# A change to a kernel

A Trainium2 kernel in Tile. Each change is traced through the code before it is run; then its result is given, and at the end why.

## The inputs

From the reference program:

~~~python
D_MODEL = 1024
BATCH = 1
SEQ = 1024
DEPTH = 1
DEC_BATCH = 1
DEC_SEQ = 256
PAST_LEN = 128
GDN_HEADS = 4
GDN_DK = 128
GDN_DV = 128
CONV_WIDTH = 5
CONV_PAD = CONV_WIDTH // 2
CHUNK = 64
DIFF_HEADS = 4
DIFF_DQK = 64
DIFF_DV = 2 * DIFF_DQK
ROPE_THETA = 500000.0
ROPE_DIM = DIFF_DQK // 4
Q_BLOCK = 128
D_FF = int(math.ceil(8 * D_MODEL / 3 / 256)) * 256
ALPHA = (2 * DEPTH) ** 0.25
INIT_BETA = (8 * DEPTH) ** -0.25
GDN_CONV_CH = 2 * GDN_HEADS * GDN_DK + GDN_HEADS * GDN_DV
GDN_Z = GDN_HEADS * GDN_DV
GDN_GATES = 4 * GDN_HEADS
DIFF_QK = DIFF_HEADS * 2 * DIFF_DQK
DIFF_VW = DIFF_HEADS * DIFF_DV
IN_COLS = GDN_CONV_CH + GDN_Z + GDN_GATES + 2 * DIFF_QK + DIFF_VW
MIX_WIDTH = GDN_HEADS * GDN_DV + DIFF_HEADS * DIFF_DV
kernel_name = "hymba_gdn_diffattn_deepnorm_encoder"
_first_inputs = setup_inputs
_narrow_inputs = setup_inputs
~~~

The reference program's inputs, by name, type and shape:

~~~text
x_prompt: float32 [1, 1024, 1024]
x_sample: float32 [1, 256, 1024]
w_in: float32 [1, 1024, 3600]
conv_w: float32 [1, 5, 1536]
a_log: float32 [1, 2, 4]
dt_bias: float32 [1, 2, 4]
gdn_norm_g: float32 [1, 128]
lam_qk: float32 [1, 4, 64]
diff_norm_g: float32 [1, 128]
w_out: float32 [1, 1024, 1024]
ln1_g: float32 [1, 1024]
ln1_b: float32 [1, 1024]
w_gate_up: float32 [1, 1024, 5632]
w_down: float32 [1, 2816, 1024]
ln2_g: float32 [1, 1024]
ln2_b: float32 [1, 1024]
~~~

## The kernel

This version passes the check below. Parts that the changes do not touch are left out, as marked.

~~~python
import math
from contextlib import ExitStack, nullcontext
import concourse.bass as bass
import concourse.tile as tile
from concourse import mybir
from concourse._compat import with_exitstack
F32 = mybir.dt.float32
F32R = mybir.dt.float32r
AF = mybir.ActivationFunctionType
ALU = mybir.AluOpType
AX = mybir.AxisListType
PSUM = bass.MemoryType.PSUM
DRAM = bass.MemoryType.DRAM
P = 128
DM = 1024
KT = DM // P
FF = 2816
NFF = FF // P
H = 4
TOK = (256, 1024)
NT = (2, 8)
ALPHA = 2.0 ** 0.25
LAM_INIT = 0.8 - 0.6 * math.exp(-0.3 * 0)
C_Z, C_G, C_DQ, C_DK, C_DV = 1536, 2048, 2064, 2576, 3088
DEEP = 2
AHEAD = 3
ORDER = ((1, 0), (0, None), (1, 1), (1, 2), (1, 3))
# ... lines 28 to 40 left out
def f32(ap):
    return ap.bitcast(F32)
# ... lines 43 to 59 left out
    with k.tc.tile_pool(name="id_tmp", bufs=1) as tp:
# ... lines 61 to 79 left out
    with k.tc.tile_pool(name="ld_small", bufs=1, side="right") as tp:
# ... lines 81 to 84 left out
        ps = k.pg.tile([P, 512], F32, tag="gp", name="cw_ps")
# ... lines 86 to 99 left out
        pr = tp.tile([P, 2, 64], F32, name="lpr")
        lv = lq.rearrange("p (a b c) -> p a b c", a=2, b=2)
        nc.vector.tensor_tensor(out=pr, in0=lv[:, :, 0, :], in1=lv[:, :, 1, :], op=ALU.mult)
        sm = tp.tile([P, 2], F32, name="lsm")
# ... lines 104 to 121 left out
                ps = k.pt.tile([P, 512], F32, tag="tp", name="xps")
# ... lines 123 to 142 left out
    W = []
# ... lines 144 to 154 left out
        for hi, lo, consume in W:
            ps = k.pm.tile([P, 512], F32, tag="mm", name="dps")
# ... lines 157 to 163 left out
    W = []
# ... lines 165 to 173 left out
        hi = wp.tile([P, KT, 272], F32R, tag=f"nhi{part}", name="nhi")
        lo = wp.tile([P, KT, 272], F32R, tag=f"nlo{part}", name="nlo")
# ... lines 176 to 184 left out
        hi, lo, n = W[part]
# ... lines 186 to 189 left out
            ps = k.pm.tile([P, 512], F32, tag="mm", name="nps")
# ... lines 191 to 200 left out
    nc, V, A = k.nc, k.nc.vector, k.nc.scalar
# ... lines 202 to 209 left out
    A.activation(G.beta, xb, AF.Exp, scale=-1.0)
    V.tensor_scalar(out=G.beta, in0=G.beta, scalar1=1.0, scalar2=None, op0=ALU.add)
    V.reciprocal(out=G.beta, in_=G.beta)
    G.nbeta = t("nbeta", ap)
    V.tensor_scalar(out=G.nbeta, in0=G.beta, scalar1=-1.0, scalar2=None, op0=ALU.mult)
    y, a, s, s2, pl = t("gy"), t("ga"), t("gs"), t("gs2"), t("gpl")
    nt = NT[si]
    V.tensor_tensor(out=y.rearrange("p (a b) -> p a b", a=8), in0=xg,
                    in1=k.dtb.unsqueeze(2).to_broadcast([P, 8, nt]), op=ALU.add)
    V.scalar_tensor_tensor(out=a, in0=y, scalar=-1.0, in1=y, op0=ALU.mult, op1=ALU.max)
    A.activation(a, a, AF.Exp, scale=-1.0)
    V.tensor_scalar(out=s, in0=a, scalar1=2.0, scalar2=None, op0=ALU.add)
    V.reciprocal(out=s, in_=s)
    V.tensor_tensor(out=s, in0=s, in1=a, op=ALU.mult)
    V.tensor_tensor(out=s2, in0=s, in1=s, op=ALU.mult)
    V.tensor_scalar(out=pl, in0=s2, scalar1=2.0 / 19, scalar2=2.0 / 17, op0=ALU.mult, op1=ALU.add)
    for d in (15, 13, 11, 9, 7, 5, 3, 1):
        V.tensor_tensor(out=pl, in0=pl, in1=s2, op=ALU.mult)
        V.tensor_scalar(out=pl, in0=pl, scalar1=2.0 / d, scalar2=None, op0=ALU.add)
    V.tensor_tensor(out=pl, in0=pl, in1=s, op=ALU.mult)
    g = t("g")
    V.scalar_tensor_tensor(out=g, in0=y, scalar=0.0, in1=pl, op0=ALU.max, op1=ALU.add)
    gv = g.rearrange("p (a b) -> p a b", a=8)
    V.tensor_tensor(out=gv, in0=gv, in1=k.nea.unsqueeze(2).to_broadcast([P, 8, nt]), op=ALU.mult)
    ps = k.pg.tile([P, 512], F32, tag="gp", name="gcps")
# ... lines 235 to 240 left out
    pt = k.pg.tile([P, 512], F32, tag="gp", name="gcT_ps")
# ... lines 242 to 246 left out
    V.tensor_tensor(out=G.ekd, in0=ps[:, n8:2 * n8], in1=gc, op=ALU.subtract)
    A.activation(G.ekd, G.ekd, AF.Exp)
    V.tensor_tensor(out=G.ekd[:, 0:h8], in0=G.ekd[:, 0:h8], in1=G.nbeta[:, 0:h8], op=ALU.mult)
    A.activation(G.egt, ps[:, n8:2 * n8], AF.Exp)
    A.activation(G.egc, gc, AF.Exp)
    V.tensor_scalar(out=G.negc, in0=G.egc, scalar1=-1.0, scalar2=None, op0=ALU.mult)
    return G
def rsqrt_small(k, x, n, pool, tag):
    nc, V = k.nc, k.nc.vector
# ... lines 256 to 258 left out
    V.scalar_tensor_tensor(out=t, in0=r, scalar=-0.5, in1=r, op0=ALU.mult, op1=ALU.mult)
    V.tensor_tensor(out=t, in0=t, in1=x, op=ALU.mult)
    V.scalar_tensor_tensor(out=r, in0=t, scalar=1.5, in1=r, op0=ALU.add, op1=ALU.mult)
    return r
def conv_silu(k, si, role, vh, pad):
    nc, V = k.nc, k.nc.vector
# ... lines 265 to 271 left out
        V.tensor_scalar(out=out, in0=pad[:, so:so + n], scalar1=k.cw[:, ti:ti + 1], scalar2=None, op0=ALU.mult)
# ... lines 273 to 277 left out
def prep_front(k, si, vh, c3, G, N, flag, room):
    nc, V, A, PO = k.nc, k.nc.vector, k.nc.scalar, k.nc.gpsimd
    gp = k.gp1
    raw = gp.tile([P, 2, 8, P], F32, tag="raw", name="raw")
    ss = gp.tile([P, 2, 8], F32, tag="ss", name="ss")
# ... lines 283 to 285 left out
            ps = k.pt.tile([P, 512], F32, tag="tp", name="nat_ps")
# ... lines 287 to 295 left out
        sq = gp.tile([P, 8, P], F32, tag="kq", name="sq")
        for role in range(2):
            A.activation(sq[:, 4 * role:4 * role + 4], raw[:, role, u0:u0 + 4], AF.Square)
        V.tensor_reduce(out=ss[:, :, u0:u0 + 4], in_=sq.rearrange("p (a b) c -> p a b c", a=2), op=ALU.add, axis=AX.X)
        yield
    flag.done = True
    sf = ss.rearrange("p a b -> p (a b)")
    V.tensor_scalar(out=sf, in0=sf, scalar1=1e-6, scalar2=None, op0=ALU.add)
    rs = rsqrt_small(k, sf, 16, gp, "l2")
    V.tensor_scalar(out=rs[:, 0:8], in0=rs[:, 0:8], scalar1=P ** -0.5, scalar2=None, op0=ALU.mult)
    rv = raw.rearrange("p a b c -> p (a b) c")
    V.tensor_tensor(out=rv, in0=rv, in1=rs.unsqueeze(2).to_broadcast([P, 16, P]), op=ALU.mult)
# ... lines 308 to 314 left out
def prep_group(k, si, vh, g, raw, G, N):
    nc, V, A, PO = k.nc, k.nc.vector, k.nc.scalar, k.nc.gpsimd
    rec = k.S.rec[si][vh][g]
    u0 = 4 * g
    gp = k.gp1
# ... lines 320 to 325 left out
        ps = k.pt.tile([P, 512], F32, tag="tp", name="t_ps")
# ... lines 327 to 335 left out
        PO.affine_select(out=e, in_=src, compare_op=ALU.is_ge, fill=-30000.0 * scale, base=0,
                         pattern=[[0, 4], [sign, P]], channel_multiplier=-sign)
        A.activation(e, e, AF.Exp, scale=scale)
    e_f, e_n = cumulated(0, "e_f"), cumulated(1, "e_n")
    yield
    V.tensor_tensor(out=e_f, in0=e_f, in1=bc(G.gc, 0), op=ALU.subtract)
    decay(e_f, e_f, 1.0, 1)
    PO.tensor_tensor(out=e_f, in0=e_f, in1=bc(G.nbeta, 0), op=ALU.mult)
# ... lines 344 to 346 left out
        ps = k.pg.tile([P, 512], F32, tag="gp", name="kq_ps")
# ... lines 348 to 353 left out
    V.tensor_tensor(out=e_n, in0=e_n, in1=bc(G.gc, 1), op=ALU.subtract)
# ... lines 355 to 358 left out
        V.tensor_tensor(out=N[d][:, u0:u0 + 4, :], in0=KQ[:, :, 0, :], in1=e, op=ALU.mult)
# ... lines 360 to 365 left out
        V.tensor_tensor(out=e, in0=KQ[:, :, 1, :], in1=e, op=ALU.mult)
# ... lines 367 to 370 left out
    PO.tensor_tensor(out=e_n, in0=e_n, in1=bc(G.nbeta, 1), op=ALU.mult)
# ... lines 372 to 375 left out
        PO.tensor_tensor(out=kd, in0=raw[:, 1, u0:u0 + 4], in1=bc(G.ekd, d), op=ALU.mult)
        nc.sync.dma_start(out=rec[:, :, 2 + 6 * d, :], in_=kd)
    yield
def invert_blocks(k, si, vh):
    nc, V, PO = k.nc, k.nc.vector, k.nc.gpsimd
# ... lines 381 to 383 left out
    U, tmp, T, R = k.Ub, k.itmp, k.iT, k.iR
    def prod(n0, n1, n2, i0, i1, o):
        tv = view(tmp, 0, [[n1 * n2, n0], [n2, n1], [1, n2]])
        V.tensor_tensor(out=tv, in0=view(*i0), in1=view(*i1), op=ALU.mult)
        V.tensor_reduce(out=view(*o), in_=tv, op=ALU.add, axis=AX.X)
    yield
    V.tensor_copy(view(U, 1, [[66, 16]]), view(Wb, 1, [[66, 16]]))
    for s in (2, 4):
        M = 16 // s
        for step in range(2):
            src, so = (Wb, s) if step == 0 else (U, 0)
# ... lines 395 to 418 left out
    nc, V, U = k.nc, k.nc.vector, k.Ub
# ... lines 420 to 431 left out
def invert_levels(k, si, vh, N, G):
    nc, V, A, PO = k.nc, k.nc.vector, k.nc.scalar, k.nc.gpsimd
# ... lines 434 to 436 left out
    lo, up = slice(0, 64), slice(64, 128)
# ... lines 438 to 444 left out
    ps = k.pi.tile([P, 512], F32, tag="inv", name="inv_ps")
    for x, y in ((0, 1), (2, 3)):
        for d in range(2):
            U, D = k.UD[d]
# ... lines 449 to 452 left out
    ps = k.pi.tile([P, 512], F32, tag="inv", name="inv_ps")
    out = []
    for d in range(2):
        U, D = k.UD[d]
# ... lines 457 to 466 left out
    for d in range(2):
        U, D = k.UD[d]
        ps = k.pi.tile([P, 512], F32, tag="inv", name="inv_ps")
# ... lines 470 to 472 left out
    ps = k.pi.tile([P, 512], F32, tag="inv", name="inv_ps")
    U, D = k.UD[0]
# ... lines 475 to 480 left out
    PO.tensor_tensor(out=Db, in0=Db, in1=G.nbeta[:, off:off + 8].unsqueeze(2).to_broadcast([P, 8, P]), op=ALU.mult)
    for g in range(2):
        for d, res in ((0, U), (1, Db)):
# ... lines 484 to 486 left out
    for _ in range(n):
# ... lines 488 to 492 left out
def phase_a(k):
    nc, tc = k.nc, k.tc
    with ExitStack() as es:
        pool = lambda name, bufs, **kw: es.enter_context(tc.tile_pool(name=name, bufs=bufs, **kw))
        k.pt = pool("pt", 2, space=PSUM)
# ... lines 498 to 504 left out
        with tc.tile_pool(name="a_tmp", bufs=1) as tp:
            setup_masks(k, tp)
            gates = [tp.tile([P, 16, NT[si]], F32, name=f"gates{si}") for si in range(2)]
            with tc.tile_pool(name="wnat", bufs=1) as wn, tc.tile_pool(name="a_stg", bufs=2) as stg, \
                    tc.tile_pool(name="a_xs", bufs=4) as xs:
                ahead = [load_x(k, xs, 1, c) for c in range(XA)]
                W = load_nat(k, wn)
# ... lines 512 to 541 left out
        def stage_of(line, nxt, sooner=0):
# ... lines 543 to 548 left out
            if line and not line[0][0] and (nxt is None or not nxt):
                _, rest = line.pop(0)
# ... lines 551 to 573 left out
        def stage(dst):
            def put(si, o, n, ps):
                st = k.wp.tile([P, 512], F32, tag="st", name="st")
                nc.scalar.copy(st[:, :n], ps)
                nc.scalar.dma_start(out=dst(si)[:, o:o + n], in_=st[:, :n])
            return put
        def putz(h):
            def put(si, o, n, ps):
                st = k.wp.tile([P, 512], F32, tag="st", name="zst")
                nc.scalar.activation(st[:, :n], ps, AF.Silu)
                nc.scalar.dma_start(out=k.S.zs[si][h][:, o:o + n], in_=st[:, :n])
# ... lines 585 to 593 left out
        for h in range(H):
            c3 = []
            for role in range(3):
                to_scratch = stage(lambda si, role=role, h=h: k.S.qs[role][:, h])
                pad = pads[(3 * h + role) % 2]
                def put(si, o, n, ps):
                    if si == 1:
                        nc.scalar.copy(pad[:, 2 + o:2 + o + n], ps)
                        if o:
                            wait(flag)
                            c3.append(conv_silu(k, 1, role, h, pad))
                    else:
                        to_scratch(si, o, n, ps)
# ... lines 607 to 660 left out
def attn_load(k, a):
    nc, V, A = k.nc, k.nc.vector, k.nc.scalar
    si, h = a.si, a.h
    def rows(t0, m):
        raw = k.ar.tile([P, 1024], F32, tag="araw", name="araw")
        if si == 1:
            src = k.S.dqk[1][t0 + h, 64 * m:64 * m + 64, :]
            nc.sync.dma_start(out=raw, in_=src.unsqueeze(0).to_broadcast([2, 64, 1024]))
        else:
            src = k.S.dqk[0][t0:t0 + H, 64 * m:64 * m + 64, :].rearrange("h p n -> p h n")
# ... lines 671 to 695 left out
    a.ss = k.asm.tile([P, 8], F32, tag="ass", name="ass")
    a.s0 = k.asm.tile([P, 8], F32, tag="as0", name="as0")
def attn_scores(k, a, i, on_v):
# ... lines 699 to 702 left out
    pr = []
    st = k.asm.tile([P, 4], F32, tag="ast", name="ast")
# ... lines 705 to 736 left out
def attn_out(k, a, qp, tt):
# ... lines 738 to 745 left out
    for j in range(2):
        sq = k.asq.tile([P, P], F32, tag="asq", name="asq")
# ... lines 748 to 768 left out
def attn_run(k, gens, advance):
    hs = [attn_new(k, i % 2, *o) for i, o in enumerate(ORDER)]
# ... lines 771 to 789 left out
    ready = [scores(j) for j in range(DEEP)]
    pend = []
    tt = None
    todo = 0.0
    for j, (a, i) in enumerate(tiles):
# ... lines 795 to 802 left out
        if i % 2 == 0:
            tt = k.ab.tile([P, 8, 256], F32, tag="tt", name="tt")
# ... lines 805 to 826 left out
def chain(k, si, hs):
# ... lines 828 to 830 left out
    ch = [(h, d) for h in hs for d in range(2)]
    tag = f"S{hs[0]}"
    S = k.cs.tile([P, 4, P], F32, tag=tag, name="S")
# ... lines 834 to 836 left out
    nxt = [chain_load(k, si, ch, 0, p) for p in range(2)]
    for step in range(nt):
# ... lines 839 to 845 left out
        up = cs[0] < cs[1]
        o4 = acc[:, :, min(cs):max(cs) + 1:max(cs) - min(cs), :]
        at = [2 * (j // 2) + (j % 2 if up else 1 - j % 2) for j in range(4)]
        if step:
            if step < nt - 1:
                S2 = k.cs.tile([P, 4, P], F32, tag=tag, name="S")
# ... lines 852 to 871 left out
        ps = k.pt.tile([P, 512], F32, tag="tp", name="vn_ps")
# ... lines 873 to 875 left out
        A.copy(vn, ps.rearrange("p (a b) -> p a b", a=4))
        if step + 1 < nt:
            nxt[0] = chain_load(k, si, ch, step + 1, 0)
        yield
        if step < nt - 1:
            ps = k.pt.tile([P, 512], F32, tag="tp", name="ds_ps")
            for j in range(4):
                nc.tensor.matmul(j4(ps, j), lhsT=cur[j][5], rhs=vn[:, j, :], start=True, stop=True)
            if step:
                V.tensor_tensor(out=S2, in0=S2, in1=ps.rearrange("p (a b) -> p a b", a=4), op=ALU.subtract)
                S = S2
            else:
                A.activation(S, ps.rearrange("p (a b) -> p a b", a=4), AF.Copy, scale=-1.0)
        ps = k.pt.tile([P, 512], F32, tag="tp", name="at_ps")
# ... lines 890 to 894 left out
        else:
            V.tensor_tensor(out=o4, in0=o4, in1=pv, op=ALU.subtract)
        if step + 1 < nt:
            nxt[1] = chain_load(k, si, ch, step + 1, 1)
        yield
    for h in hs:
        yield from chain_finish(k, si, h, oacc[h])
def chain_finish(k, si, h, o):
    nc, V, A = k.nc, k.nc.vector, k.nc.scalar
    n, nt = TOK[si], NT[si]
    sq = k.cf.tile([P, 1024], F32, tag="csq", name="csq")[:, :n]
    z = k.cf.tile([P, 1024], F32, tag="cz", name="cz")[:, :n]
    nc.sync.dma_start(out=z, in_=k.S.zs[si][h])
    sv = sq.rearrange("p (a b) -> p a b", b=P)
    A.activation(sv, o, AF.Square)
    ss = k.cf.tile([P, 8], F32, tag="css", name="css")[:, :nt]
    V.tensor_reduce(out=ss, in_=sv, op=ALU.add, axis=AX.X)
    V.tensor_scalar(out=ss, in0=ss, scalar1=1.0 / P, scalar2=1e-6, op0=ALU.mult, op1=ALU.add)
    r = rsqrt_small(k, ss, nt, k.cf, "crms")
    k.nc.gpsimd.tensor_tensor(out=o, in0=o, in1=r.unsqueeze(2).to_broadcast([P, nt, P]), op=ALU.mult)
    yield
    for bo, w in blocks(n):
        ps = k.pt.tile([P, 512], F32, tag="tp", name="ot_ps")
# ... lines 918 to 920 left out
        yield
    nc.sync.dma_start(out=k.S.oT[si][h], in_=z)
def phase_b(k, right):
    nc, tc = k.nc, k.tc
    with ExitStack() as es, ExitStack() as ec:
        pool = lambda name, bufs, **kw: es.enter_context(tc.tile_pool(name=name, bufs=bufs, **kw))
        k.pS = pool("b_pS", 2, space=PSUM)
        k.pt = pool("b_pt", 4, space=PSUM)
# ... lines 929 to 937 left out
        rpool = lambda name, bufs: ec.enter_context(tc.tile_pool(name=name, bufs=bufs, side="right"))
        k.cf, k.co, k.ct, k.cs, k.cl = (rpool("b_c" + n, m) for n, m in (("f", 1), ("o", 2), ("t", 2), ("s", 2), ("l", 12)))
        def thread(hs):
            for _ in range(STAG * hs[0] // 2):
                yield
            for si in (1, 0):
                yield from chain(k, si, hs)
        threads = [[thread((0, 1))], [thread((2, 3))]]
        gens = []
        def weights():
            ec.close()
            yield from load_wout(k, right)
        tail = [weights()]
        def advance(i):
            if threads[i]:
                run_all(threads[i])
            elif i == 0 and not threads[1]:
# ... lines 955 to 961 left out
def ln_load(k, g, b, tiles):
    for t, src in zip(tiles, (g, b)):
        k.nc.sync.dma_start(out=t, in_=src[0].partition_broadcast(P))
    return tiles
def layer_norm(k, t, gb, pool, dst, share=False):
    nc, V = k.nc, k.nc.vector
    st = pool.tile([P, 2, 6], F32, tag="lst", name="lst")
    for i in range(2):
        V.bn_stats(out=st[:, i, :], in_=t[:, 512 * i:512 * i + 512])
    mv = pool.tile([P, 2], F32, tag="lmv", name="lmv")
    V.bn_aggr(out=mv, in_=st)
    va = pool.tile([P, 1], F32, tag="lva", name="lva")
    V.tensor_scalar(out=va, in0=mv[:, 1:2], scalar1=1e-5, scalar2=None, op0=ALU.add)
    V.scalar_tensor_tensor(out=t, in0=t, scalar=mv[:, 0:1], in1=gb[0], op0=ALU.subtract, op1=ALU.mult)
    r = rsqrt_small(k, va, 1, pool, "ln")
    if share:
        nc.scalar.activation(t, t, AF.Copy, scale=r)
        parts = ((nc.gpsimd, 0, 512), (V, 512, 1024)) if share == 2 else ((nc.gpsimd, 0, 1024),)
        for e, a, b in parts:
            e.tensor_tensor(out=t[:, a:b], in0=t[:, a:b], in1=gb[1][:, a:b], op=ALU.add)
            nc.sync.dma_start(out=dst[:, a:b], in_=t[:, a:b])
    else:
        for h in (slice(0, 512), slice(512, 1024)):
            V.scalar_tensor_tensor(out=t[:, h], in0=t[:, h], scalar=r, in1=gb[1][:, h], op0=ALU.mult, op1=ALU.add)
            nc.sync.dma_start(out=dst[:, h], in_=t[:, h])
def load_wout(k, right):
    pool = right.enter_context(k.tc.tile_pool(name="wout", bufs=1, side="right"))
    wv = k.w_out[0].rearrange("(k p) f -> p k f", p=P)
    k.woh = pool.tile([P, KT, DM], F32R, name="woh")
    k.wol = pool.tile([P, KT, DM], F32R, name="wol")
    for i in range(KT):
        raw = k.ar.tile([P, DM], F32, tag="araw", name="worw")
        k.nc.sync.dma_start(out=raw, in_=wv[:, i, :])
        k.nc.scalar.copy(k.woh[:, i, :], raw)
        k.nc.vector.tensor_tensor(out=k.wol[:, i, :], in0=raw, in1=f32(k.woh[:, i, :]), op=ALU.subtract)
        yield
def phase_c(k):
    nc, tc, V, A = k.nc, k.tc, k.nc.vector, k.nc.scalar
    with ExitStack() as es:
        pool = lambda name, bufs: es.enter_context(tc.tile_pool(name=name, bufs=bufs, side="right"))
        op, cp = pool("c_o", 2), pool("c_x", 3)
        sm, gp = pool("c_s", 2), pool("c_gb", 1)
        gb = [gp.tile([P, DM], F32, name="ln1_" + n) for n in "gb"]
        def transposes(t, xt):
            lo = (t % 4) * P
            for b in range(2):
                ps = k.pt.tile([P, 512], F32, tag="tp", name="x1_ps")
                for i in range(4):
                    nc.tensor.transpose(ps[:, i * P:(i + 1) * P], xt[:, (4 * b + i) * P:(4 * b + i + 1) * P], k.ident)
                pv = ps.rearrange("p (a b) -> p a b", a=4)
                if t >= 8:
                    h, l = [x[:, 4 * b:4 * b + 4, lo:lo + P] for x in k.xs]
                elif t < 4:
                    h, l = [x[:, :, lo:lo + P] for x in k.B[b, 0]]
                else:
                    A.copy(k.Braw[b][:, :, lo:lo + P], pv)
                    if b == 0:
                        continue
                    h, l = [x[:, :, lo:lo + P] for x in k.B[1, 1]]
                A.copy(h, pv)
                V.tensor_tensor(out=l, in0=pv, in1=f32(h), op=ALU.subtract)
        pend = []
        for t in (8, 9, 0, 1, 2, 3, 4, 5, 6, 7):
# ... lines 1025 to 1027 left out
            xt = cp.tile([P, DM], F32, tag="xt", name="xt")
            nc.sync.dma_start(out=xt, in_=k.x[si][c * P:(c + 1) * P, :])
            if t == 8:
                ln_load(k, k.ln1_g, k.ln1_b, gb)
            if t == 2:
                k.raws = [pair_raw(k, 0), pair_raw(k, 1)]
# ... lines 1034 to 1036 left out
            for o in (0, 512):
                ps = k.pm.tile([P, 512], F32, tag="mm", name="om_ps")
                mm3(nc, ps, lambda i: oh[:, i, :], lambda i: ol[:, i, :],
                    lambda i: k.woh[:, i, o:o + 512], lambda i: k.wol[:, i, o:o + 512], KT)
                V.scalar_tensor_tensor(out=xt[:, o:o + 512], in0=xt[:, o:o + 512], scalar=ALPHA, in1=ps,
                                       op0=ALU.mult, op1=ALU.add)
            layer_norm(k, xt, gb, sm, k.S.x1[t])
            pend.append((t, xt))
            if len(pend) > LAG:
                transposes(*pend.pop(0))
        for p in pend:
            transposes(*p)
def pair_raw(k, u):
    c = (u % 2) * FF + (u // 2) * 2 * P
    raw = k.wr.tile([P, KT, 2 * P], F32, tag="w", name="wraw")
# ... lines 1052 to 1076 stand in the diff
    for j, (a, b, i) in enumerate(seq):
        m = nc.tensor.matmul(ps, lhsT=a(i), rhs=b(i), start=start and j == 0, stop=stop and j == len(seq) - 1,
# ... lines 1079 to 1147 stand in the diff
            for x in (u3, p1, u2):
# ... lines 1149 to 1294 stand in the diff
    nc = tc.nc
    k = Ctx()
    k.nc, k.tc = nc, tc
    k.x = [x_sample[0], x_prompt[0]]
    k.y = [y_sample[0], y_prompt[0]]
    k.w_in, k.conv_w, k.a_log, k.dt_bias, k.gdn_norm_g = w_in, conv_w, a_log, dt_bias, gdn_norm_g
    k.lam_qk, k.diff_norm_g, k.w_out, k.ln1_g, k.ln1_b = lam_qk, diff_norm_g, w_out, ln1_g, ln1_b
    k.w_gate_up, k.w_down, k.ln2_g, k.ln2_b, k.rope_cs = w_gate_up, w_down, ln2_g, ln2_b, rope_cs
    k.padn, k.G, k.x_hl = 0, [None, None], [None, None]
    S = k.S = Ctx()
    dr = ctx.enter_context(tc.tile_pool(name="scratch", bufs=1, space=DRAM))
    for n, sh in (("gc", lambda s: (8 * NT[s], P)), ("dv", lambda s: (NT[s], P, 512)), ("dqk", lambda s: (8, P, TOK[s])), ("zs", lambda s: (H, P, TOK[s])),
                  ("rec", lambda s: (H if s else 1, 2, P, 4, 9, P)), ("nblk", lambda s: (H if s else 1, 2, 8, 4, 32, 32)),
                  ("ublk", lambda s: (H if s else 1, 2, 2, 8, 4, 32, 32)), ("oT", lambda s: (8, P, TOK[s]))):
# ... lines 1309 to 1348 stand in the diff
    ang = (inv[:, None] * np.arange(TOK[1], dtype=np.float32)[None, :]).astype(np.float32)
    return np.stack([np.cos(ang), np.sin(ang)]).astype(np.float32)
_INS = ['x_prompt', 'x_sample', 'w_in', 'conv_w', 'a_log', 'dt_bias', 'gdn_norm_g', 'lam_qk', 'diff_norm_g',
        'w_out', 'ln1_g', 'ln1_b', 'w_gate_up', 'w_down', 'ln2_g', 'ln2_b', 'rope_cs']
_OUTS = [((1, 1024, 1024), 'float32'), ((1, 256, 1024), 'float32')]
def kernel(**inputs):
    import numpy as _np
    import concourse.bacc as _bacc
    import concourse.tile as _tile
    from concourse import mybir as _mybir
    from concourse.bass_utils import run_bass_kernel_spmd as _run
    inputs = dict(inputs, rope_cs=rope_table())
    nc = _bacc.Bacc("TRN2", target_bir_lowering=False, num_devices=1)
    arrays, args = {}, []
    for name in _INS:
        a = _np.ascontiguousarray(inputs[name])
        arrays[f"in_{name}_dram"] = a
        args.append(nc.dram_tensor(f"in_{name}_dram", a.shape, _mybir.dt.from_np(a.dtype), kind="ExternalInput").ap())
    for i, (shape, dtype) in enumerate(_OUTS):
        dt = _mybir.dt.from_np(_np.dtype(dtype))
        args.append(nc.dram_tensor(f"out_{i}_dram", shape, dt, kind="ExternalOutput").ap())
# ... lines 1370 to 1372 left out
    return tuple(r.results[0][f"out_{i}_dram"] for i in range(len(_OUTS)))
~~~

## The check

Each version is built for the chip and then run in the instruction-level simulator with its race detector on. The run must end, and the outputs must be finite and agree with the reference within bounds. A version can fail by a data race, a semaphore race, a deadlock, NaN or inf, wrong values, a read of memory that it has not written, or a refusal by the build. The simulator fills memory that was never written with NaN and refuses most reads of bytes that still belong to an earlier tile. Tile gives a tile its slot at its first write; tiles of one tag take their slots in the order in which the code first writes them, while other ready work may be reordered; a deadlock over slots is found when the kernel is built.

## Change 1, to the kernel above

~~~diff
--- before.py
+++ after.py
@@ -1052,25 +1052,34 @@
     k.nc.sync.dma_start(out=raw, in_=k.w_gate_up[0].rearrange("(k p) f -> p k f", p=P)[:, :, c:c + 2 * P])
     return raw
 def x_sums(k, pool):
-    nc, V, A, PO = k.nc, k.nc.vector, k.nc.scalar, k.nc.gpsimd
+    V, A = k.nc.vector, k.nc.scalar
     T = {}
     for n in (1, 2, 3, 4):
         T[n] = [pool.tile([P, 4, 512], F32R, name=f"T{n}{p}") for p in "hl"]
     B12, B22 = k.Braw
+    t = {}
+    def sub(n, c, a, b, op=ALU.subtract):
+        if (n, c) not in t:
+            t[n, c] = k.post.tile([P, 512], F32, tag="post", name=f"t{n}")
+        V.tensor_tensor(out=t[n, c], in0=a, in1=b, op=op)
+        return t[n, c]
+    def split(n, c):
+        h, l = T[n][0][:, c], T[n][1][:, c]
+        A.copy(h, t[n, c])
+        V.tensor_tensor(out=l, in0=t[n, c], in1=f32(h), op=ALU.subtract)
+    v = lambda x, c: f32(x[:, c])
     for c in range(4):
-        v = lambda x: f32(x[:, c])
-        t1, t2, t3, t4 = [k.post.tile([P, 512], F32, tag="post", name=f"t{n}") for n in (1, 2, 3, 4)]
-        sub = lambda e, o, a, b: e.tensor_tensor(out=o, in0=a, in1=b, op=ALU.subtract)
-        sub(V, t1, B12[:, c], v(k.B[0, 0][0]))
-        sub(V, t1, t1, v(k.B[0, 0][1]))
-        sub(V, t2, B22[:, c], t1)
-        sub(PO, t3, B22[:, c], B12[:, c])
-        sub(V, t4, v(k.B[1, 0][0]), t2)
-        V.tensor_tensor(out=t4, in0=t4, in1=v(k.B[1, 0][1]), op=ALU.add)
-        for n, t, e in ((2, t2, V), (3, t3, PO), (1, t1, V), (4, t4, PO)):
-            h, l = T[n][0][:, c], T[n][1][:, c]
-            A.copy(h, t)
-            e.tensor_tensor(out=l, in0=t, in1=f32(h), op=ALU.subtract)
+        sub(1, c, B12[:, c], v(k.B[0, 0][0], c))
+        sub(1, c, t[1, c], v(k.B[0, 0][1], c))
+        sub(2, c, B22[:, c], t[1, c])
+        split(2, c)
+        split(1, c)
+        sub(4, c, v(k.B[1, 0][0], c), t[2, c])
+        sub(4, c, t[4, c], v(k.B[1, 0][1], c), ALU.add)
+        split(4, c)
+    for c in range(4):
+        sub(3, c, B22[:, c], B12[:, c])
+        split(3, c)
     return T
 def mm7(nc, ps, s, t, n, start, stop=True, again=False):
     seq = [(s[0], t[1], i) for i in range(n)] + [(s[0], t[0], i) for i in range(n)] + [(s[1], t[0], i) for i in range(n)]
@@ -1079,69 +1088,68 @@
                              skip_group_check=again)
     return m
 def sweep_up(k, T, release):
-    nc, tc, V, A, PO = k.nc, k.tc, k.nc.vector, k.nc.scalar, k.nc.gpsimd
+    nc, tc, V, A = k.nc, k.tc, k.nc.vector, k.nc.scalar
     NU = 2 * (NFF // 2)
     part = lambda x, o=0: lambda i: x[:, o + i, :]
-    count = [0]
     def split(src):
         hi = k.sp.tile([P, 4, P], F32R, tag="sp", name="sph")
         lo = k.sp.tile([P, 4, P], F32R, tag="sp", name="spl")
         A.copy(hi, src)
-        count[0] += 1
-        (V if count[0] % 4 == 0 else PO).tensor_tensor(out=lo, in0=src, in1=f32(hi), op=ALU.subtract)
+        V.tensor_tensor(out=lo, in0=src, in1=f32(hi), op=ALU.subtract)
         return part(hi), part(lo)
     def post(name):
         return k.post.tile([P, 512], F32, tag="post", name=name)
+    def tt(o, a, b, op):
+        V.tensor_tensor(out=o, in0=a, in1=b, op=op)
+        return o
+    def tmp(a, b, op):
+        return tt(k.tmp.tile([P, 512], F32, tag="t", name="wsum").rearrange("p (a b) -> p a b", a=4), a, b, op)
     X = {}
     for n, t in (("11", k.B[0, 0]), ("21", k.B[1, 0]), ("22", k.B[1, 1]), ("T1", T[1]), ("T2", T[2]), ("T3", T[3]), ("T4", T[4])):
         X[n] = [part(x) for x in t]
     S = [[part(x, o) for x in k.xs] for o in (0, 4)]
-    gate = None
-    for u in range(NU):
+    gate = {}
+    def unit(u):
         R = k.raws.pop(0)
-        if u + 2 < NU:
-            k.raws.append(pair_raw(k, u + 2))
         A11, A12, A21, A22 = [R[:, 4 * kh:4 * kh + 4, P * f:P * f + P] for f in range(2) for kh in range(2)]
-        def tmp(a, b, op):
-            t = k.tmp.tile([P, 512], F32, tag="t", name="wsum").rearrange("p (a b) -> p a b", a=4)
-            V.tensor_tensor(out=t, in0=a, in1=b, op=op)
-            return t
         px = k.pm.tile([P, 512], F32, tag="mm", name="gx_ps")
-        py = k.pt.tile([P, 512], F32, tag="tp", name="gy_ps")
-        pz = k.pm.tile([P, 512], F32, tag="mm", name="gz_ps")
         pq = k.pt.tile([P, 512], F32, tag="tp", name="gs_ps")
         p1, u2, u3 = post("p1"), post("u2"), post("u3")
-        s1 = tmp(A21, A22, ALU.add)
-        s2 = tmp(s1, A11, ALU.subtract)
         a = split(A11)
         mm7(nc, px, a, X["11"], 4, True)
         A.copy(p1, px)
         mm7(nc, pq[:, 0:256], a, S[0], 4, True, False)
-        a12 = split(A12)
-        if u == 0:
-            done = mm7(nc, pq[:, 0:256], a12, S[1], 4, False)
-        mm7(nc, py, split(s2), X["T2"], 4, True)
-        V.tensor_tensor(out=u2, in0=py, in1=p1, op=ALU.add)
-        mm7(nc, px, a12, X["21"], 4, False, again=True)
-        if u:
-            done = mm7(nc, pq[:, 0:256], a12, S[1], 4, False)
-        s3 = tmp(A11, A21, ALU.subtract)
-        mm7(nc, py, split(s3), X["T3"], 4, False, again=True)
-        V.tensor_tensor(out=u3, in0=py, in1=p1, op=ALU.add)
+        a = split(A12)
+        done = mm7(nc, pq[:, 0:256], a, S[1], 4, False)
+        mm7(nc, px, a, X["21"], 4, False, again=True)
         a = split(A21)
         with tc.issue_after(done.ins):
             mm7(nc, pq[:, 256:512], a, S[0], 4, True, False)
+        a = split(A22)
+        mm7(nc, pq[:, 256:512], a, S[1], 4, False)
+        if u < 2:
+            yield
+            a = split(A22)
+        py = k.pt.tile([P, 512], F32, tag="tp", name="gy_ps")
+        pz = k.pm.tile([P, 512], F32, tag="mm", name="gz_ps")
+        if u + 2 < NU:
+            k.raws.append(pair_raw(k, u + 2))
+        s1 = tmp(A21, A22, ALU.add)
+        s2 = tmp(s1, A11, ALU.subtract)
+        mm7(nc, py, split(s2), X["T2"], 4, True)
+        tt(u2, py, p1, ALU.add)
+        s3 = tmp(A11, A21, ALU.subtract)
+        mm7(nc, py, split(s3), X["T3"], 4, False, again=True)
+        tt(u3, py, p1, ALU.add)
+        mm7(nc, pz, split(s1), X["T1"], 4, True)
+        tt(u3, pz, u3, ALU.add)
+        mm7(nc, py, a, X["T4"], 4, False, again=True)
+        tt(p1, py, p1, ALU.add)
         s4 = tmp(A12, s2, ALU.subtract)
-        mm7(nc, pz, split(s1), X["T1"], 4, True)
-        V.tensor_tensor(out=u3, in0=pz, in1=u3, op=ALU.add)
-        a = split(A22)
-        mm7(nc, py, a, X["T4"], 4, False, again=True)
-        V.tensor_tensor(out=p1, in0=py, in1=p1, op=ALU.add)
         if u == NU - 1:
             release()
-        mm7(nc, pq[:, 256:512], a, S[1], 4, False)
         mm7(nc, pz, split(s4), X["22"], 4, False, again=True)
-        V.tensor_tensor(out=u2, in0=pz, in1=u2, op=ALU.add)
+        tt(u2, pz, u2, ALU.add)
         if u % 2 == 0:
             c11 = post("sg")
             A.activation(c11, px, AF.Silu)
@@ -1149,146 +1157,152 @@
                 A.activation(x, x, AF.Silu)
             sq = post("sgs")
             A.activation(sq, pq, AF.Silu)
-            gate = (c11, u2, p1, u3, sq)
-            continue
-        c11, c12, c21, c22, sq = gate
-        hd = k.S.h[u // 2]
-        V.tensor_tensor(out=c11, in0=px, in1=c11, op=ALU.mult)
-        nc.sync.dma_start(out=hd[:, 0, 0:512], in_=c11)
-        for g, x, f, o in ((c22, u3, 1, 640), (c21, p1, 1, 0), (c12, u2, 0, 640)):
-            PO.tensor_tensor(out=x, in0=x, in1=g, op=ALU.mult)
-            nc.sync.dma_start(out=hd[:, f, o:o + 512], in_=x)
-        V.tensor_tensor(out=sq, in0=pq, in1=sq, op=ALU.mult)
-        for f in range(2):
-            nc.sync.dma_start(out=hd[:, f].rearrange("p (a b) -> p a b", a=2)[:, :, 512:640],
-                              in_=sq[:, 256 * f:256 * f + 256].rearrange("p (a b) -> p a b", a=2))
-def sweep_down(k, es):
-    nc, tc, V, A, PO = k.nc, k.tc, k.nc.vector, k.nc.scalar, k.nc.gpsimd
+            gate[u] = (c11, u2, p1, u3, sq)
+        else:
+            finish(u // 2, px, pq, (u2, p1, u3), *gate.pop(u - 1))
+    def finish(p, px, pq, up, c11, c12, c21, c22, sq):
+        put = lambda i, x, s: (nc.sync.dma_start(out=k.S.s[p, i - 1][:, 0:512], in_=x),
+                               nc.sync.dma_start(out=k.S.s[p, i - 1][:, 512:640], in_=s))
+        tt(sq, pq, sq, ALU.mult)
+        q = lambda j: sq[:, P * j:P * j + P]
+        h11 = tt(c11, px, c11, ALU.mult)
+        put(1, h11, q(0))
+        h22 = tt(up[2], up[2], c22, ALU.mult)
+        put(4, h22, q(3))
+        h12 = tt(up[1], up[1], c21, ALU.mult)
+        put(2, h12, q(2))
+        h21 = tt(up[0], up[0], c12, ALU.mult)
+        z = post("hss")
+        w = [z[:, P * j:P * j + P] for j in range(4)]
+        s1 = tt(post("hs1"), h21, h22, ALU.add)
+        tt(w[0], q(1), q(3), ALU.add)
+        put(5, s1, w[0])
+        s2 = tt(post("hs2"), s1, h11, ALU.subtract)
+        tt(w[1], w[0], q(0), ALU.subtract)
+        put(6, s2, w[1])
+        s3 = tt(h21, h11, h21, ALU.subtract)
+        tt(w[2], q(0), q(1), ALU.subtract)
+        put(7, s3, w[2])
+        s4 = tt(post("hs4"), h12, s2, ALU.subtract)
+        tt(w[3], q(2), w[1], ALU.subtract)
+        put(3, s4, w[3])
+    def down_sums(p):
+        W = k.wr.tile([P, 2, 2, 512], F32, tag="w", name="wdraw")
+        nc.sync.dma_start(out=W, in_=wd_pair(k, p).rearrange("(t p) (o f) -> p t o f", p=P, o=2))
+        B11, B12, B21, B22 = [W[:, t, o] for t in range(2) for o in range(2)]
+        t1 = tt(B11, B12, B11, ALU.subtract)
+        t3 = tt(B12, B22, B12, ALU.subtract)
+        t2 = tt(B22, B22, t1, ALU.subtract)
+        tt(B21, B21, t2, ALU.subtract)
+        nc.sync.dma_start(out=k.S.t[p], in_=W.rearrange("p t o f -> p (t o f)"))
+    pair = [unit(0), unit(1)]
+    for g in pair:
+        next(g)
+    for g in pair:
+        for _ in g:
+            pass
+    for u in range(2, NU):
+        for _ in unit(u):
+            pass
+        if u % 2 == 0:
+            down_sums(u // 2 - 1)
+            if u == NU - 2:
+                down_sums(u // 2)
+def wd_pair(k, p):
+    return k.w_down[0][2 * P * p:2 * P * (p + 1), :]
+def sweep_down(k, es, left):
+    nc, tc, V, A = k.nc, k.tc, k.nc.vector, k.nc.scalar
     pool = lambda name, bufs, **kw: es.enter_context(tc.tile_pool(name=name, bufs=bufs, **kw))
-    hp, ssp, stp = [pool(n, b, side="right") for n, b in (("e_h", 3), ("e_ss", 8), ("e_st", 5))]
+    rs, ss = pool("e_rs", 5, side="right"), pool("e_ss", 20, side="right")
     NPR = NFF // 2
+    more = []
+    count = [0]
+    order = [(i, z) for i in (1, 6, 7, 5, 4, 2, 3) for z in range(NPR)]
     raws = {}
-    def load(p):
-        H = hp.tile([P, 2, 1280], F32, tag="h", name="hraw")
-        nc.sync.dma_start(out=H, in_=k.S.h[p])
-        W = k.wr.tile([P, 2, DM], F32, tag="w", name="wdraw")
-        nc.sync.dma_start(out=W, in_=k.w_down[0][2 * P * p:2 * P * (p + 1), :].rearrange("(t p) f -> p t f", p=P))
-        raws[p] = (H, W)
-    def splits(a, b, n=[0]):
+    def load(i, z):
+        s = rs.tile([P, 640], F32, tag="rs", name="sraw")
+        nc.sync.dma_start(out=s, in_=k.S.s[z, i - 1])
+        t = k.tmp.tile([P, 512], F32, tag="t", name="traw")
+        j = {5: 0, 7: 1, 4: 2, 6: 3}
+        src = k.S.t[z][:, 512 * j[i]:512 * j[i] + 512] if i in j else \
+            wd_pair(k, z)[P * (i > 1):P * (i > 1) + P, 512 * (i == 3):512 * (i == 3) + 512]
+        nc.sync.dma_start(out=t, in_=src)
+        return s, t
+    def operands(i, z):
         out = []
-        for pl, src, tag in ((ssp, a, "ss"), (k.sp, b, "sp")):
-            w = src.shape[-1]
-            hi, lo = [pl.tile([P, w], F32R, tag=tag, name=f"{tag}{q}") for q in "hl"]
+        n = count[0]
+        count[0] += 1
+        pools = ((more[0][0], "ss") if more and n % 12 >= 10 else (ss, "ss"),
+                 (more[0][1], "tt") if more and n % 12 >= 3 else (k.sp, "sp"))
+        for (pl, tag), src in zip(pools, load(i, z)):
+            hi, lo = [pl.tile([P, src.shape[-1]], F32R, tag=tag, name=f"{tag}{q}") for q in "hl"]
             A.copy(hi, src)
-            n[0] += 1
-            (V if n[0] % 4 == 0 else PO).tensor_tensor(out=lo, in0=src, in1=f32(hi), op=ALU.subtract)
+            V.tensor_tensor(out=lo, in0=src, in1=f32(hi), op=ALU.subtract)
             out.append((hi, lo))
         return out
-    load(0)
-    load(1)
-    yield
-    ap, gp, sm = pool("e_acc", 1), pool("e_gb", 1), pool("e_s", 2)
+    def mm(ps, ops, u, z):
+        (sh, sl), (th, tl) = ops
+        c = slice(u * P, (u + 1) * P)
+        for j, (a, b) in enumerate(((sh, tl), (sh, th), (sl, th))):
+            nc.tensor.matmul(ps, lhsT=a[:, c], rhs=b, start=z == 0 and j == 0, stop=z == NPR - 1 and j == 2)
+    ready = [operands(1, z) for z in range(3)]
+    yield
+    lpool = lambda name, bufs: left.enter_context(tc.tile_pool(name=name, bufs=bufs))
+    more.append((lpool("e_s2", 4), lpool("e_tt", 18)))
+    ap, gp, sm = lpool("e_acc", 1), lpool("e_gb", 1), lpool("e_s", 2)
     YA, YB = [[ap.tile([P, DM], F32, name=f"y{c}{u}") for u in range(5)] for c in "ab"]
-    s1, s2, s3 = [[ap.tile([P, 512], F32, name=f"s{n}{u}") for u in range(5)] for n in (1, 2, 3)]
+    U2, U3 = [[ap.tile([P, 512], F32, name=f"u{n}{u}") for u in range(5)] for n in (2, 3)]
     gb = [gp.tile([P, DM], F32, name="ln2_" + n) for n in "gb"]
     tok = [(u, u + 4) if u < 4 else (8, 9) for u in range(5)]
-    L, R_ = slice(0, 512), slice(512, 1024)
+    L, R = slice(0, 512), slice(512, 1024)
+    bank = lambda: k.pd.tile([P, 512], F32, tag="dn", name="dn_ps")
+    def add(o, a, b):
+        V.tensor_tensor(out=o, in0=a, in1=b, op=ALU.add)
+    def res(y, x):
+        V.scalar_tensor_tensor(out=y, in0=y, scalar=ALPHA, in1=x, op0=ALU.mult, op1=ALU.add)
+    def norm(u, c):
+        t = tok[u][c]
+        layer_norm(k, (YA, YB)[c][u], gb, sm, k.y[1][t * P:(t + 1) * P, :] if t < 8 else k.y[0][(t - 8) * P:(t - 7) * P, :])
+    for i in (1, 6, 7, 5, 4, 2):
+        ps = [bank() for u in range(5)]
+        for z in range(NPR):
+            ops = ready.pop(0) if ready else operands(i, z)
+            for u in range(5):
+                mm(ps[u], ops, u, z)
+        for u in range(5):
+            if i == 1:
+                A.copy(U2[u], ps[u])
+                if u == 0:
+                    for v in range(5):
+                        for c, Y in enumerate((YA, YB)):
+                            nc.sync.dma_start(out=Y[v], in_=k.S.x1[tok[v][c]])
+                res(YA[u][:, L], U2[u])
+            elif i == 6:
+                add(U2[u], ps[u], U2[u])
+            elif i == 7:
+                add(U3[u], ps[u], U2[u])
+                res(YB[u][:, L], U3[u])
+                res(YB[u][:, R], U3[u])
+            elif i == 5:
+                add(YB[u][:, R], ps[u], YB[u][:, R])
+                add(U2[u], ps[u], U2[u])
+                res(YA[u][:, R], U2[u])
+            elif i == 4:
+                add(YB[u][:, L], ps[u], YB[u][:, L])
+            else:
+                add(YA[u][:, L], ps[u], YA[u][:, L])
+        if i == 7:
+            ln_load(k, k.ln2_g, k.ln2_b, gb)
+        if i == 4:
+            for u in range(5):
+                norm(u, 1)
+    ops = [operands(3, z) for z in range(NPR)]
     for u in range(5):
-        nc.sync.dma_start(out=YA[u], in_=k.S.x1[tok[u][0]])
-        nc.sync.dma_start(out=YB[u][:, L], in_=k.S.x1[tok[u][1]][:, L])
-    dst = {1: [s1[u] for u in range(5)], 2: [YA[u][:, L] for u in range(5)], 6: [s2[u] for u in range(5)],
-           5: [YB[u][:, R_] for u in range(5)], 7: [s3[u] for u in range(5)], 3: [YA[u][:, R_] for u in range(5)],
-           4: [YB[u][:, L] for u in range(5)]}
-    groups = [(p, p + 1) for p in range(0, NPR - 1, 2)]
-    for gi, g in enumerate(groups):
-        last = gi == len(groups) - 1
-        chain = [k.pc.tile([P, 512], F32, tag="ch", name="ch_ps") for u in range(5)]
-        blk = []
-        for p in g:
-            H, W = raws.pop(p)
-            blk.append({(0, 1, 1): H[:, 0, 0:640], (0, 1, 2): H[:, 1, 0:640], (0, 2, 1): H[:, 0, 640:], (0, 2, 2): H[:, 1, 640:],
-                        (1, 1, 1): W[:, 0, L], (1, 1, 2): W[:, 0, R_], (1, 2, 1): W[:, 1, L], (1, 2, 2): W[:, 1, R_]})
-        def sums(z, which, a, b, op, e=V):
-            pl, w, tag = ((stp, 640, "st"), (k.tmp, 512, "t"))[which]
-            t = pl.tile([P, w], F32, tag=tag, name="hsum" if which == 0 else "wdsum")
-            e.tensor_tensor(out=t, in0=blk[z][a] if isinstance(a, tuple) else a, in1=blk[z][b] if isinstance(b, tuple) else b, op=op)
-            return t
-        keep = [{}, {}]
-        def operands(i, z):
-            K, b = keep[z], blk[z]
-            if i == 1:
-                return b[0, 1, 1], b[1, 1, 1]
-            if i == 2:
-                return b[0, 1, 2], b[1, 2, 1]
-            if i == 6:
-                K["S1"] = sums(z, 0, (0, 2, 1), (0, 2, 2), ALU.add)
-                K["T1"] = sums(z, 1, (1, 1, 2), (1, 1, 1), ALU.subtract)
-                K["S2"] = sums(z, 0, K["S1"], (0, 1, 1), ALU.subtract)
-                K["T2"] = sums(z, 1, (1, 2, 2), K["T1"], ALU.subtract)
-                return K["S2"], K["T2"]
-            if i == 5:
-                return K["S1"], K["T1"]
-            if i == 7:
-                return sums(z, 0, (0, 1, 1), (0, 2, 1), ALU.subtract), sums(z, 1, (1, 2, 2), (1, 1, 2), ALU.subtract)
-            if i == 3:
-                return sums(z, 0, (0, 1, 2), K["S2"], ALU.subtract), b[1, 2, 2]
-            return b[0, 2, 2], sums(z, 1, (1, 2, 1), K["T2"], ALU.subtract)
-        for i in (1, 2, 6, 5, 7, 3, 4):
-            ops = [splits(*operands(i, z)) for z in range(2)]
-            if i == 7:
-                nxt = [p for p in (g[0] + 2, g[0] + 3) if p < NPR]
-                if nxt:
-                    load(nxt[0])
-            if i == 4 and len(nxt) > 1:
-                load(nxt[1])
-            for u in range(5):
-                ps = chain[u] if i in (1, 6, 7, 4) else k.pr.tile([P, 512], F32, tag="ro", name="ro_ps")
-                c = slice(u * P, (u + 1) * P)
-                first_ = i not in (6, 7, 4)
-                for z, (s, t) in enumerate(ops):
-                    for j, (a, b) in enumerate(((s[0], t[1]), (s[0], t[0]), (s[1], t[0]))):
-                        nc.tensor.matmul(ps, lhsT=a[:, c], rhs=b, start=first_ and z == 0 and j == 0, stop=z == 1 and j == 2, skip_group_check=not first_)
-                d = dst[i][u]
-                if gi == 0 and i in (2, 3, 4):
-                    V.scalar_tensor_tensor(out=d, in0=d, scalar=ALPHA, in1=ps, op0=ALU.mult, op1=ALU.add)
-                elif gi == 0:
-                    A.copy(d, ps)
-                else:
-                    V.tensor_tensor(out=d, in0=ps, in1=d, op=ALU.add)
-                if last:
-                    add = lambda o, a, b, e=PO: e.tensor_tensor(out=o, in0=a, in1=b, op=ALU.add)
-                    if i == 2:
-                        add(d, d, s1[u])
-                    if i == 5:
-                        add(s2[u], s2[u], d)
-                    if i == 7:
-                        q = dst[5][u]
-                        add(q, q, d)
-                        xq = k.tmp.tile([P, 512], F32, tag="t", name="xq")
-                        nc.sync.dma_start(out=xq, in_=k.S.x1[tok[u][1]][:, R_])
-                        V.scalar_tensor_tensor(out=q, in0=xq, scalar=ALPHA, in1=q, op0=ALU.mult, op1=ALU.add)
-                    if i == 3:
-                        add(d, d, s2[u])
-        if gi == 1:
-            ln_load(k, k.ln2_g, k.ln2_b, gb)
-    H, W = raws.pop(NPR - 1)
-    hw = {}
-    for f in range(2):
-        for b in range(2):
-            hw[f, b] = splits(H[:, f, 640 * b:640 * b + 640], W[:, f, 512 * b:512 * b + 512])
-    for u in range(5):
-        for b, Y in ((0, YA[u]), (1, YB[u])):
-            t = tok[u][b]
-            for o in range(2):
-                ps = k.pr.tile([P, 512], F32, tag="ro", name="ro_ps") if (2 * b + o) % 2 else k.pc.tile([P, 512], F32, tag="ch", name="ch_ps")
-                c = slice(u * P, (u + 1) * P)
-                for f in range(2):
-                    s, t_ = hw[f, b][0], hw[f, o][1]
-                    for j, (x, y) in enumerate(((s[0], t_[1]), (s[0], t_[0]), (s[1], t_[0]))):
-                        nc.tensor.matmul(ps, lhsT=x[:, c], rhs=y, start=f == 0 and j == 0, stop=f == 1 and j == 2)
-                V.tensor_tensor(out=Y[:, 512 * o:512 * o + 512], in0=ps, in1=Y[:, 512 * o:512 * o + 512], op=ALU.add)
-            out = k.y[1][t * P:(t + 1) * P, :] if t < 8 else k.y[0][(t - 8) * P:(t - 7) * P, :]
-            layer_norm(k, Y, gb, sm, share=(t < 9) + (t == 8), dst=out)
+        ps = bank()
+        for z in range(NPR):
+            mm(ps, ops[z], u, z)
+        add(YA[u][:, R], ps, YA[u][:, R])
+        norm(u, 0)
 @with_exitstack
 def hymba_layer(ctx, tc, x_prompt, x_sample, w_in, conv_w, a_log, dt_bias, gdn_norm_g, lam_qk, diff_norm_g,
                 w_out, ln1_g, ln1_b, w_gate_up, w_down, ln2_g, ln2_b, rope_cs, y_prompt, y_sample):
@@ -1309,40 +1323,36 @@
         setattr(S, n, [dr.tile(list(sh(s)), F32, name=f"{n}{s}") for s in range(2)])
     S.qs = dr.tile([3, P, H, 256], F32, name="qs")
     S.x1 = dr.tile([10, P, DM], F32, name="x1s")
-    S.h = dr.tile([NFF // 2, P, 2, 1280], F32, name="hs")
+    S.s = dr.tile([NFF // 2, 7, P, 640], F32, name="hs")
+    S.t = dr.tile([NFF // 2, P, 2048], F32, name="ws")
     k.const = ctx.enter_context(tc.tile_pool(name="const", bufs=1))
     setup_ident(k)
     phase_a(k)
-    k.wr = None
-    with ExitStack() as wrs:
+    with ExitStack() as keep, ExitStack() as left:
         with ExitStack() as bs:
             with ExitStack() as right:
                 phase_b(k, right)
-                k.wr = wrs.enter_context(tc.tile_pool(name="d_wr", bufs=4))
+                k.wr = bs.enter_context(tc.tile_pool(name="d_wr", bufs=4))
                 xb = bs.enter_context(tc.tile_pool(name="d_xb", bufs=1))
                 k.xs = [xb.tile([P, KT, 256], F32R, name=f"xs{p}") for p in "hl"]
                 k.B = {ij: [xb.tile([P, 4, 512], F32R, name=f"B{ij[0]}{ij[1]}{p}") for p in "hl"] for ij in ((0, 0), (1, 0), (1, 1))}
                 k.Braw = [k.wr.tile([P, 4, 512], F32, tag="w", name=f"Braw{b}") for b in range(2)]
-                with ExitStack() as pcd:
-                    k.pm = pcd.enter_context(tc.tile_pool(name="cd_pm", bufs=4, space=PSUM))
-                    k.pt = pcd.enter_context(tc.tile_pool(name="cd_pt", bufs=4, space=PSUM))
-                    phase_c(k)
-                    right.close()
-                    k.sp = wrs.enter_context(tc.tile_pool(name="d_sp", bufs=8, side="right"))
-                    k.tmp = wrs.enter_context(tc.tile_pool(name="d_tmp", bufs=5, side="right"))
-                    k.post = bs.enter_context(tc.tile_pool(name="d_post", bufs=10))
-                    xt = ExitStack()
-                    T = x_sums(k, xt.enter_context(tc.tile_pool(name="d_xt", bufs=1, side="right")))
-                    down = sweep_down(k, wrs)
-                    def release():
-                        xt.close()
-                        next(down)
-                    sweep_up(k, T, release)
-            bs.close()
-            k.pc = wrs.enter_context(tc.tile_pool(name="d_pc", bufs=5, space=PSUM))
-            k.pr = wrs.enter_context(tc.tile_pool(name="d_pr", bufs=3, space=PSUM))
-            for _ in down:
-                pass
+                k.pm = bs.enter_context(tc.tile_pool(name="cd_pm", bufs=4, space=PSUM))
+                k.pt = bs.enter_context(tc.tile_pool(name="cd_pt", bufs=4, space=PSUM))
+                phase_c(k)
+            k.sp = keep.enter_context(tc.tile_pool(name="d_sp", bufs=7, side="right"))
+            k.tmp = keep.enter_context(tc.tile_pool(name="d_tmp", bufs=4, side="right"))
+            k.post = bs.enter_context(tc.tile_pool(name="d_post", bufs=11))
+            xt = ExitStack()
+            T = x_sums(k, xt.enter_context(tc.tile_pool(name="d_xt", bufs=1, side="right")))
+            down = sweep_down(k, keep, left)
+            def release():
+                xt.close()
+                next(down)
+            sweep_up(k, T, release)
+        k.pd = left.enter_context(tc.tile_pool(name="d_pd", bufs=8, space=PSUM))
+        for _ in down:
+            pass
 def rope_table():
     import numpy as np
     inv = (np.float32(1.0) / (np.float32(500000.0) ** (np.arange(0, 16, 2, dtype=np.float32) / np.float32(16)))).astype(np.float32)
~~~

### Trace

1. Hunks in order.
 - `x_sums`: all subtractions go to VectorE, T3 moves last; tags "post" and T tiles.
 - `sweep_up`: units become generators, units 0 and 1 interleaved; `k.sp`, `k.tmp`, `k.post`, PSUM tags "mm" and "tp".
 - `finish` and `down_sums`: write the Winograd operands to DRAM `S.s` and `S.t`.
 - `sweep_down`: seven products of 11 steps over 5 banks each; pools e_rs 5, e_ss 20, e_s2 4, e_tt 18; three operand pairs are built before the first `yield`.
 - `hymba_layer`: d_sp 8→7, d_tmp 5→4, d_post 10→11, PSUM pool d_pd 8, new stacks `keep` and `left`.

2. `x_sums`. t1 = B12 − B11 (hi, then lo), t2 = B22 − t1, t4 = B21 − t2, t3 = B22 − B12. Tags are written as t1, t2, t4 for each c, then four t3: 16 tiles over 11 slots. Each t1, t2, t4 has its last reader inside its own trip, so slots come free. The in-place `sub(1, c, t[1, c], ...)` matches element for element. Closed.

3. Do the unit sums still give the right blocks? px = P1+P2. py gathers P6, P7, then A22·T4, with T4 = B21 − T2, the negated sign, so adding is right. u2 = P1+P6, then + pz (P5+P3) = C12. u3 = P1+P6+P7+P5 = C22. p1 = C21. u3 takes pz before the s4 product joins it, and u2 after. Each `start=True` opens its own bank. pq has columns 0:256 finished (`done`) before the start at 256, and `issue_after` orders them. The second start clears bits only, and the first group has no matmul left. Right.

4. Slots with two units open. Part one takes px0, pq0, px1, pq1; part two adds py0 and pz0: at most 3 or 4 per PSUM tag of 4. "post": the gate holds 5, unit 1 holds 3, making 8. In `finish`, the three old gate tiles c22, c21, c12 die before hs1; then 5 live + hs1, hss, hs2, hs4 = 9 of 11. "w": R0 and R1 live with raw2 and raw3 in the Braw slots: 4 of 4. Braw's last readers are in `x_sums`. No cycle.

5. `finish` layout. q(0), q(1) are f0 with token halves 0 and 1; q(2), q(3) are f1. h12 = token half 0, f1 = C21 with q(2); h21 = C12 with q(1). s1 = h21+h22 and q1+q3; s2 = s1−h11; s3 = h11−h21, overwriting h21 after its last other reader; s4 = h12−s2 with q2−w1. All agree.

6. `down_sums`. W blocks become T1, T3, B21−T2, T2 at column blocks 0, 1, 2, 3; `j = {5: 0, 7: 1, 4: 2, 6: 3}` fits. Pairs: u=2 writes p=0, u=18 writes p=8, u=20 writes 9 and 10: all 11 before release. Products 1, 2, 3 read w_down at (0,0), (128,0), (128,512): B11, B21, B22. U2, U3, U4 and the ALPHA factors are each applied once to every half of YA and YB. Values agree.

7. Space. Up stage, left: 32768 (wr) + 16384 + 49152 (xb) + 22528 (post) = 120832. Right: 14336 + 8192 + 65536 = 88064. Total 208896 bytes beside the constants, below the old 118784 + 92160 = 210944. e_rs + e_ss = 12800 + 51200 = 64000, inside the 65536 of xt. Down stage: left 116736 plus small tiles, right 86528, about 203300. This fits wherever the old total did.

8. Product 3 holds 11 operand pairs at once, n = 66..76. n%12 is 6..11, 0..4. e_s2 gets two pairs (4 tiles of 4), e_ss nine (18 of 20), e_tt eight (16 of 18), sp three (6 of 7). It fits.

9. The same count at `release()` in u = 21. Before it stands `s4 = tmp(A12, s2, ALU.subtract)`; after it `mm7(nc, pz, split(s4), X["22"], ...)`. In between, `next(down)` runs `ready = [operands(1, z) for z in range(3)]`. `more` is empty, so the second operand goes to `(k.sp, "sp")` for n = 0, 1, 2: hi and lo each, 6 tiles in tag "sp". Then `split(s4)` writes two more, `sph` and `spl`. That is 8 live tiles in a pool of `bufs=7`. The tmp tag holds s4 + a raw at a time, which is fine.

10. Which release gives `spl` a slot? Earlier sp tiles (the s1, s2, s3 splits, A21, A22) all finish ahead and leave 7 free. The six ready tiles take 6 in code order, `sph` the seventh. A ready tile is last read by `mm(ps[u], ops, u, z)` of product 1; the first pair ends only after all five u, which write five banks of `k.pd`. d_pd has 8 banks, all of PSUM, opened after cd_pm and cd_pt closed, so it stands on the bank of pz.

11. pz lives until `tt(u2, pz, u2, ALU.add)`, which needs the s4 product, whose last four matmuls read `spl` (`(s[0], t[1])`, then `s[0]`, then `s[1]`); the group cannot end without `spl`. So `spl` waits for pair (1,0), pair (1,0) for five d_pd banks, and a d_pd bank over pz for `spl`. pz has tag "mm", pool cd_pm, four of the eight banks; five d_pd tiles in order from the pool's start would cover them all if both pools start at the same bank.

12. Could it escape? px, pq and py can be freed without pz, but pair (1,0) could run only if its matmuls were let pass ahead of the s4 product. That needs at least a placement which avoids the pz bank, and a d_pd that does not wait for all users of cd_pm and cd_pt. Correction to step 8: 7 slots suffice for product 3 but not for the hand-over.

13. Weighing. Arithmetic, DRAM layout, other tags and space close. One count does not: eight live sp tiles over seven slots, with the way out leading through banks that include the one the eighth tile must free. The forecast is a slot deadlock found at build, with the escape of step 12 as the remaining doubt.

Verdict before the run: it deadlocks (chance of passing: 30 in 100).

### Result

The version deadlocked.

~~~text
DeadlockException: Deadlock detected!
Tile spl_14321 (needed by I-14323, InstTensorTensor from kernel.py::1098) is waiting for a slot of tag 'sp' of pool 'd_sp' (bufs=7); all of that tag's slots are held by sph_14292, sph_14304, sph_14316, sph_14320, spl_14293, spl_14305, spl_14317.
Tile traw_14546 (needed by I-14547, InstDMACopy from kernel.py::1229) is waiting for a slot of tag 't' of pool 'd_tmp' (bufs=4); all of that tag's slots are held by traw_14465, traw_14492, traw_14519, wsum_14275.
Tile ssh_14735 (needed by I-14737, InstTensorCopy from kernel.py::1239) is waiting for a slot of tag 'ss' of pool 'e_ss' (bufs=20); all of that tag's slots are held by ssh_14288, ssh_14300, ssh_14312, ssh_14467, ssh_14494, ssh_14521, ssh_14548, ssh_14575, ssh_14602, ssh_14629, ssl_14289, ssl_14301, ssl_14313, ssl_14468, ssl_14495, ssl_14522, ssl_14549, ssl_14576, ssl_14603, ssl_14630.
Tile sraw_14866 (needed by I-14867, InstDMACopy from kernel.py::1224) is waiting for a slot of tag 'rs' of pool 'e_rs' (bufs=5); all of that tag's slots are held by sraw_14731, sraw_14758, sraw_14785, sraw_14812, sraw_14839.
If the tiles on a line above must be live at the same time, raise bufs= for their tag or give some of them another tag.
  line 1380, in kernel: with _tile.TileContext(nc, schedule_with_timeline_sim=True) as tc:
~~~

## Trying a fix

Step 9 found it: `spl_14321` is the `lo` tile of `split(s4)`; the seven holders are six `ready` tiles plus `sph_14320`. One repair is to leave two `sp` slots for that split. Preparing two pairs does so without the SBUF an eighth slot would take.

~~~diff
--- before.py
+++ after.py
@@ -1246,5 +1246,5 @@
         for j, (a, b) in enumerate(((sh, tl), (sh, th), (sl, th))):
             nc.tensor.matmul(ps, lhsT=a[:, c], rhs=b, start=z == 0 and j == 0, stop=z == NPR - 1 and j == 2)
-    ready = [operands(1, z) for z in range(3)]
+    ready = [operands(1, z) for z in range(2)]
     yield
     lpool = lambda name, bufs: left.enter_context(tc.tile_pool(name=name, bufs=bufs))
~~~

Four early tiles plus two for `split(s4)` make 6 of 7, so pz completes without a d_pd bank. Pair z=2 is built after the `yield` but keeps n=2 and its place in `k.sp`; later counts, product 3's included, stay as traced. No pool grows. The other three waits in the message lie downstream of this one. What remains is a fault in the down stage that the deadlock kept from running. Chance of passing: 86 in 100.

The patched version passed the check.

The pass confirms that two fewer early tiles break the jam, and the down stage, which the deadlock had kept from running, holds too; the patched version was not run on a chip. The patch cures the fault. It gives up preparing the third operand pair at the hand-over. An eighth `d_sp` slot is another place, untested: it adds 2048 bytes and brings step 7's total to the old 210944.

## Why change 1 failed

The rule comes from the stated slot order: tiles of one tag are first written in code order. Whatever `next(down)` takes from `sp` therefore stands ahead of the s4 pair, and may outlast it only if both fit together. In the original kernel `d_sp` had 8 buffers, and `next(down)` issued only `load(0)` and `load(1)`, which take no `sp` tile.

The link through the pz bank in steps 10 and 11 is likely but not shown, since the message names no PSUM wait.

On a chip. The build stops while the instructions are being ordered, so no program exists and nothing reaches a chip.

The trace in hindsight. Step 9 decided it, by its count of eight tiles over seven slots.
Step 9's remark on the tmp tag is about the hand-over, and the message does not contradict it: the three `traw` that it lists bear numbers above `spl_14321`, so they belong to pairs loaded after the `yield`. With four slots unchanged the patched version passes, so that wait followed from the jam.
Steps 11 and 12 rest on a guess about which banks the five d_pd tiles take; that such a tile waits for the last use of the older tile on its bytes is no guess. The deadlock shows that the escape of step 12 did not happen, but not which bank held it up.
The byte totals of step 7 hold, and so do the counts of step 8 (66 to 76; 4, 18, 16 and 6 tiles). The patch leaves step 8's counts as they are, because each pair keeps its n.

To carry over. When a hand-over call inside a producer loop starts to allocate long-lived tiles from a tag the producer still uses, count them together with the producer's remaining tiles, in code order, and check whether any of their readers, up to the last, needs space that the producer has yet to free.
